# A change to a kernel

A Trainium2 kernel in Tile for eight cores. Each change is traced through the code before it is run; then its result is given, and at the end why.

## The reference

~~~python
import math
import jax, jax.numpy as jnp
from jax import lax
import numpy as np
D_MODEL = 1024
BATCH = 1
SEQ = 1024
DEPTH = 2
HEAD_DIM = 64
N_DIFF_HEADS = 6
DIFF_QK_DIM = HEAD_DIM // 2
N_GQA_HEADS = 6
N_GQA_KV_HEADS = 2
GQA_GROUP = N_GQA_HEADS // N_GQA_KV_HEADS
N_MEM_HEADS = 4
N_MEM = 256
GRID_W = 64
Q_BLOCK = 128
ROPE_THETA = 10000.0
NORM_EPS = 1e-6
DIFF_W = N_DIFF_HEADS * HEAD_DIM
GQA_W = N_GQA_HEADS * HEAD_DIM
GQA_KV_W = N_GQA_KV_HEADS * HEAD_DIM
MEM_W = N_MEM_HEADS * HEAD_DIM
D_MIX = DIFF_W + GQA_W + MEM_W
IN_SIZES = [DIFF_W, DIFF_W, DIFF_W, DIFF_W, GQA_W, GQA_KV_W, GQA_KV_W, GQA_W, MEM_W, MEM_W]
D_IN = sum(IN_SIZES)
IN_OFFSETS = [int(v) for v in np.cumsum(IN_SIZES)[:-1]]
kernel_name = "hybrid_diffattn_axialgqa_memxattn_encoder"
def rms_norm(x, g):
    xf = x.astype(jnp.float32)
    y = xf * lax.rsqrt(jnp.mean(xf * xf, axis=-1, keepdims=True) + NORM_EPS)
    return (y * g.astype(jnp.float32)).astype(x.dtype)
def rope_tables(pos, dim):
    inv = ROPE_THETA ** (-jnp.arange(0, dim, 2, dtype=jnp.float32) / dim)
    ang = pos.astype(jnp.float32)[:, None] * inv[None, :]
    return jnp.cos(ang), jnp.sin(ang)
def apply_rope(x, cos, sin):
    xf = x.astype(jnp.float32)
    half = xf.shape[-1] // 2
    x1, x2 = xf[..., :half], xf[..., half:]
    return jnp.concatenate([x1 * cos - x2 * sin, x2 * cos + x1 * sin], axis=-1).astype(x.dtype)
def apply_axial_rope(x, row_cs, col_cs):
    half = x.shape[-1] // 2
    return jnp.concatenate([apply_rope(x[..., :half], *row_cs),
                            apply_rope(x[..., half:], *col_cs)], axis=-1)
def diff_attention(q1, q2, k1, k2, v, lam):
    B, H, S, d = q1.shape
    nb = S // Q_BLOCK
    scale = d ** -0.5
    def blockify(q):
        return jnp.moveaxis(q.reshape(B, H, nb, Q_BLOCK, d), 2, 0)
    def one(qs):
        a, b = qs
        s1 = jnp.einsum('bhqd,bhkd->bhqk', a, k1).astype(jnp.float32) * scale
        s2 = jnp.einsum('bhqd,bhkd->bhqk', b, k2).astype(jnp.float32) * scale
        p = jax.nn.softmax(s1, axis=-1) - lam * jax.nn.softmax(s2, axis=-1)
        return jnp.einsum('bhqk,bhke->bhqe', p.astype(v.dtype), v)
    o = lax.map(one, (blockify(q1), blockify(q2)))
    return jnp.moveaxis(o, 0, 2).reshape(B, H, S, v.shape[-1])
def gqa_attention(q, k, v):
    B, Hk, G, S, d = q.shape
    nb = S // Q_BLOCK
    scale = d ** -0.5
    qb = jnp.moveaxis(q.reshape(B, Hk, G, nb, Q_BLOCK, d), 3, 0)
    def one(qblk):
        s = jnp.einsum('bhgqd,bhkd->bhgqk', qblk, k).astype(jnp.float32) * scale
        p = jax.nn.softmax(s, axis=-1)
        return jnp.einsum('bhgqk,bhkd->bhgqd', p.astype(v.dtype), v)
    o = lax.map(one, qb)
    return jnp.moveaxis(o, 0, 3).reshape(B, Hk, G, S, d)
def setup_float32(seed: int = 0) -> dict:
    key = jax.random.key(0)
    ks = jax.random.split(key, 14)
    f32 = jnp.float32
    n = jax.random.normal
    return {
        "x": n(ks[0], (BATCH, SEQ, D_MODEL), f32),
        "mem": n(ks[1], (BATCH, N_MEM, D_MODEL), f32),
        "pre_norm": 1.0 + 0.02 * n(ks[2], (DEPTH, D_MODEL), f32),
        "w_in": n(ks[3], (DEPTH, D_MODEL, D_IN), f32) * D_MODEL ** -0.5,
        "diff_lambda": 0.1 * n(ks[4], (DEPTH, 4, DIFF_QK_DIM), f32),
        "diff_subln": 1.0 + 0.02 * n(ks[5], (DEPTH, HEAD_DIM), f32),
        "gqa_q_norm": 1.0 + 0.02 * n(ks[6], (DEPTH, HEAD_DIM), f32),
        "gqa_k_norm": 1.0 + 0.02 * n(ks[7], (DEPTH, HEAD_DIM), f32),
        "mem_norm": 1.0 + 0.02 * n(ks[8], (DEPTH, D_MODEL), f32),
        "w_mem_kv": n(ks[9], (DEPTH, D_MODEL, 2 * MEM_W), f32) * D_MODEL ** -0.5,
        "w_out": n(ks[10], (DEPTH, D_MIX, D_MODEL), f32) * D_MIX ** -0.5,
        "post_norm": 1.0 + 0.02 * n(ks[11], (DEPTH, D_MODEL), f32),
    }
def reference_float32(x, mem, pre_norm, w_in, diff_lambda, diff_subln, gqa_q_norm, gqa_k_norm,
              mem_norm, w_mem_kv, w_out, post_norm):
    B, S, _ = x.shape
    M = mem.shape[1]
    ROWS = S // GRID_W
    t = jnp.arange(S, dtype=jnp.int32)
    row = jnp.repeat(jnp.arange(ROWS, dtype=jnp.int32), GRID_W)
    col = jnp.tile(jnp.arange(GRID_W, dtype=jnp.int32), ROWS)
    lin_cs = rope_tables(t, DIFF_QK_DIM)
    row_cs = rope_tables(row, HEAD_DIM // 2)
    col_cs = rope_tables(col, HEAD_DIM // 2)
    for l in range(DEPTH):
        lambda_init = 0.8 - 0.6 * math.exp(-0.3 * l)
        h = rms_norm(x, pre_norm[l])
        proj = h @ w_in[l]
        (dq, dk, dv, dgate, gq, gk, gv, ggate, mq, mgate) = jnp.split(proj, IN_OFFSETS, axis=-1)
        dq = apply_rope(dq.reshape(B, S, N_DIFF_HEADS, 2, DIFF_QK_DIM).transpose(0, 2, 3, 1, 4), *lin_cs)
        dk = apply_rope(dk.reshape(B, S, N_DIFF_HEADS, 2, DIFF_QK_DIM).transpose(0, 2, 3, 1, 4), *lin_cs)
        dv = dv.reshape(B, S, N_DIFF_HEADS, HEAD_DIM).transpose(0, 2, 1, 3)
        lp = diff_lambda[l].astype(jnp.float32)
        lam = jnp.exp(jnp.sum(lp[0] * lp[1])) - jnp.exp(jnp.sum(lp[2] * lp[3])) + lambda_init
        oa = diff_attention(dq[:, :, 0], dq[:, :, 1], dk[:, :, 0], dk[:, :, 1], dv, lam)
        oa = rms_norm(oa, diff_subln[l]) * (1.0 - lambda_init)
        oa = oa.transpose(0, 2, 1, 3).reshape(B, S, DIFF_W) * jax.nn.silu(dgate)
        gq = rms_norm(gq.reshape(B, S, N_GQA_HEADS, HEAD_DIM).transpose(0, 2, 1, 3), gqa_q_norm[l])
        gq = apply_axial_rope(gq, row_cs, col_cs).reshape(B, N_GQA_KV_HEADS, GQA_GROUP, S, HEAD_DIM)
        gk = rms_norm(gk.reshape(B, S, N_GQA_KV_HEADS, HEAD_DIM).transpose(0, 2, 1, 3), gqa_k_norm[l])
        gk = apply_axial_rope(gk, row_cs, col_cs)
        gv = gv.reshape(B, S, N_GQA_KV_HEADS, HEAD_DIM).transpose(0, 2, 1, 3)
        ob = gqa_attention(gq, gk, gv).reshape(B, N_GQA_HEADS, S, HEAD_DIM)
        ob = ob.transpose(0, 2, 1, 3).reshape(B, S, GQA_W) * jax.nn.silu(ggate)
        mkv = rms_norm(mem, mem_norm[l]) @ w_mem_kv[l]
        mk, mv = jnp.split(mkv, 2, axis=-1)
        mk = mk.reshape(B, M, N_MEM_HEADS, HEAD_DIM).transpose(0, 2, 1, 3)
        mv = mv.reshape(B, M, N_MEM_HEADS, HEAD_DIM).transpose(0, 2, 1, 3)
        mq = mq.reshape(B, S, N_MEM_HEADS, HEAD_DIM).transpose(0, 2, 1, 3)
        sm = jnp.einsum('bhsd,bhmd->bhsm', mq, mk).astype(jnp.float32) * HEAD_DIM ** -0.5
        pm = jax.nn.softmax(sm, axis=-1)
        om = jnp.einsum('bhsm,bhmd->bhsd', pm.astype(mv.dtype), mv)
        om = om.transpose(0, 2, 1, 3).reshape(B, S, MEM_W) * jax.nn.silu(mgate)
        y = jnp.concatenate([oa, ob, om], axis=-1) @ w_out[l]
        x = x + rms_norm(y, post_norm[l])
    return x
_drawn_inputs = setup_float32
def setup_float32(seed=0):
    import zlib
    import numpy as np
    out = dict(_drawn_inputs(seed))
    spreads = {}
    factors = {'gqa_q_norm': 8.0,
     'gqa_k_norm': 8.0,
     'mem_norm': 8.0,
     'diff_lambda': 4.883,
     'diff_subln': 8.0}
    for name, (base, spread) in spreads.items():
        noise = np.random.default_rng([zlib.crc32(name.encode()), seed]).standard_normal(out[name].shape)
        drawn = base * np.exp(spread * noise) if base else spread * noise
        out[name] = __import__('jax').numpy.asarray(drawn.astype(out[name].dtype))
    for name, factor in factors.items():
        out[name] = (out[name] * factor).astype(out[name].dtype)
    return out
def setup_inputs():
    return {k: jnp.asarray(v).astype(jnp.bfloat16) for k, v in setup_float32(0).items()}
def reference(**inputs):
    out = reference_float32(**{k: v.astype(jnp.float32) for k, v in inputs.items()})
    return jax.tree.map(lambda v: v.astype(jnp.bfloat16), out)
~~~

## The kernel

This version passes the check below. Parts that the changes do not touch are left out, as marked.

~~~python
import math
from contextlib import ExitStack
import numpy as np
import concourse.bass as bass
from concourse import mybir
F32 = mybir.dt.float32
BF = mybir.dt.bfloat16
FP16 = mybir.dt.float16
AF = mybir.ActivationFunctionType
ALU = mybir.AluOpType
AX = mybir.AxisListType
GROUPS = [list(range(8))]
EPS = 1e-6
DW = 384 + 390
GW = 256 + 130
MW = 260
# ... lines 17 to 24 left out
def _tables():
    t = np.arange(1024)
    inv = 10000.0 ** (-np.arange(0, 32, 2, dtype=np.float64) / 32)
    def cs(pos):
        a = pos[:, None] * inv[None, :]
        return np.cos(a), np.sin(a)
    lc, ls = cs(t)
    rc, rs = cs(t // 64)
    cc, s_c = cs(t % 64)
# ... lines 34 to 36 left out
def kernel(tc, ins, outs):
    nc = tc.nc
    out = outs[0]
    V, S, P, T = nc.vector, nc.scalar, nc.gpsimd, nc.tensor
# ... lines 41 to 46 left out
    eyes = nc.inline_tensor(np.eye(128, dtype=np.float16), name="eye_table")
    with ExitStack() as es:
        cp = es.enter_context(tc.sbuf_pool(name="consts", bufs=1))
        wp = es.enter_context(tc.sbuf_pool(name="weights", bufs=1))
        sb = es.enter_context(tc.sbuf_pool(name="work", bufs=2))
        pp = es.enter_context(tc.psum_pool(name="psum", bufs=1))
        ET = mybir.EngineType
        es.enter_context(tc.manual_schedule(engines={ET.PE, ET.Activation, ET.DVE, ET.SP}))
        def ps_s(dt=F32):
            return pp.tile([128, 512 if dt == F32 else 1024], dt, tag="s", bufs=3, name="ps_s")
        def ps_st():
            return pp.tile([128, 2, 512], F32, tag="st", bufs=2, name="ps_st")
        def ps_pv():
            return pp.tile([128, 512], F32, tag="pv", bufs=1, name="ps_pv")
        x0 = cp.tile([128, 1024], BF, name="x0")
        nc.sync.dma_start(out=x0[:], in_=ins["x"][0, :, :])
        ident = cp.tile([128, 128], FP16, name="ident")
        nc.scalar.dma_start(out=ident[:], in_=eyes[:, :])
        gpre_r = cp.tile([16, 128], BF, name="gpre_r")
        nc.scalar.dma_start(out=gpre_r[:], in_=ins["pre_norm"][:, :].rearrange("l (k p) -> (l k) p", p=128))
        pid = nc.gpsimd.partition_id()
        rope = cp.tile([128, 194], F32, name="rope")
        P.dma_start(out=rope[:], in_=table[bass.ds(pid * 128, 128), :])
        srcs = [ins["w_in"][l, :, :].rearrange("(k p) c -> p k c", p=128) for l in range(2)]
        cols = {
# ... lines 72 to 75 left out
            "gq": (1536, 1920),
            "m": (2560, 3072),
            "dg": (1152, 1536),
            "gg": (2176, 2560),
        }
        def load_w(l, nm):
            lo, hi = cols[nm]
            t = wp.tile([128, 8, hi - lo], BF, tag="w" + nm, name="w" + nm)
            nc.sync.dma_start(out=t[:], in_=srcs[l][:, :, lo:hi])
            ws[l][nm] = t
        def load_wout(l):
            t = wp.tile([128, 8, 1024], BF, tag="wout", name="wout")
            nc.sync.dma_start(out=t[:], in_=ins["w_out"][l, :, :].rearrange("(k p) c -> p k c", p=128))
            wout.append(t)
        ws = [{}, {}]
        wout = []
        for nm in ("dk", "dv", "dq"):
            load_w(0, nm)
        gmem_r = cp.tile([8, 128], BF, name="gmem_r")
        nc.scalar.dma_start(out=gmem_r[:], in_=ins["mem_norm"][0, :].rearrange("(k p) -> k p", p=128))
        gkn = cp.tile([128, 2, 64], BF, name="gkn")
        nc.scalar.dma_start(out=gkn[:], in_=ins["gqa_k_norm"][:, :].partition_broadcast(128))
        gqn = cp.tile([128, 2, 64], BF, name="gqn")
        nc.scalar.dma_start(out=gqn[:], in_=ins["gqa_q_norm"][:, :].partition_broadcast(128))
        sln = cp.tile([128, 2, 64], BF, name="sln")
        nc.scalar.dma_start(out=sln[:], in_=ins["diff_subln"][:, :].partition_broadcast(128))
        dlm = cp.tile([128, 2, 4, 32], BF, name="dlm")
        nc.scalar.dma_start(out=dlm[:], in_=ins["diff_lambda"][:, :, :].partition_broadcast(128))
        load_w(0, "g")
        memt = cp.tile([128, 2, 1024], BF, name="memt")
# ... lines 106 to 114 stand in the diff
        pg_ = cp.tile([128, GW], FP16, name="pg_")
        P.memset(pd_[:, 384:], 1.0)
        qbd = cp.tile([128, 3, 4, 128], FP16, name="qbd")
        V.memset(qbd[:], 0.0)
        identb = cp.tile([128, 128], BF, name="identb")
        V.tensor_copy(identb[:], ident[:])
        def rsqrt(ss, n, scale, tag):
            a = sb.tile([128, n], F32, tag=tag + "a", name=tag + "a")
            P.tensor_scalar(a[:], ss, scale, EPS, ALU.mult, ALU.add)
            r = sb.tile([128, n], F32, tag=tag + "r", name=tag + "r")
            P.tensor_tensor(r[:], a[:], mhalf[:, :n], ALU.pow)
            return r
        gT = cp.tile([128, 16], F32, name="gT")
        pt = ps_s(BF)
# ... lines 129 to 139 left out
        pm = cp.tile([128, MW], FP16, name="pm")
        vm = cp.tile([128, MW], FP16, name="vm")
        subg = cp.tile([128, 2, 64], F32, name="subg")
        neglam = cp.tile([128, 2], F32, name="neglam")
        def axial_tables(g, l, scale, nm):
            c = cp.tile([128, 64], FP16, name=f"c_{nm}{l}")
            s = cp.tile([128, 64], FP16, name=f"s_{nm}{l}")
            gf = cp.tile([128, 64], F32, name=f"g_{nm}{l}")
            P.tensor_scalar(gf[:], g[:, l, :], scale, 0.0, ALU.mult, ALU.add)
            P.tensor_tensor(c[:], acos, gf[:], ALU.mult)
            s4 = s[:].rearrange("p (b t d) -> p b t d", b=2, t=2)
            a4 = asin.rearrange("p (b t d) -> p b t d", b=2, t=2)
            g4 = gf[:].rearrange("p (b t d) -> p b t d", b=2, t=2)
            P.tensor_tensor(s4[:, :, 0, :], a4[:, :, 0, :], g4[:, :, 1, :], ALU.mult)
            P.tensor_tensor(s4[:, :, 1, :], a4[:, :, 1, :], g4[:, :, 0, :], ALU.mult)
            return c, s
        big = cp.tile([128, 8 * (DW + GW)], FP16, name="big")
        dall = big[:, 0 : 8 * DW].rearrange("p (r f) -> p r f", r=8)
# ... lines 158 to 167 stand in the diff
            for k in range(8):
                T.matmul(p[:, 0:n], lhsT=hT[:, k, :], rhs=w[:, k, :], start=(k == 0), stop=(k == 7))
            return p
        def rope_lin(xs, nb, o):
            x4 = xs.rearrange("p (b t d) -> p b t d", b=nb, t=2)
            t1 = sb.tile([128, nb, 32], FP16, tag="r1", name="r1")
            t2 = sb.tile([128, nb, 2, 16], FP16, tag="r2", name="r2")
            V.tensor_tensor(t1[:], xs.rearrange("p (b d) -> p b d", b=nb), bc(lcos[:], 1, nb), ALU.mult)
            V.tensor_tensor(t2[:, :, 0, :], x4[:, :, 1, :], bc(lsin[:, 0:16], 1, nb), ALU.mult)
            V.tensor_tensor(t2[:, :, 1, :], x4[:, :, 0, :], bc(lsin[:, 16:32], 1, nb), ALU.mult)
            V.tensor_tensor(o, t1[:].rearrange("p b d -> p (b d)"), t2[:].rearrange("p b t d -> p (b t d)"), ALU.add)
        def rope_axial_a(xs, nh, tab, tag):
# ... lines 180 to 182 left out
            V.tensor_tensor(sq[:], x3, x3, ALU.mult)
            ss = sb.tile([128, nh], F32, tag="hss", name="hss")
            V.tensor_reduce(ss[:], sq[:], AX.X, ALU.add)
# ... lines 186 to 190 left out
            V.tensor_tensor(t1[:], x3, bc(c[:], 1, nh), ALU.mult)
            for t in range(2):
                V.tensor_tensor(t2[:, :, :, t, :], x5[:, :, :, 1 - t, :], bc(s4[:, :, t, :], 1, nh), ALU.mult)
            t3 = sb.tile([128, nh, 64], FP16, tag="r3", name="r3")
            V.tensor_tensor(t3[:], t1[:], t2[:].rearrange("p h b t d -> p h (b t d)"), ALU.add)
            return t3, r
        def rope_axial_b(tr, o):
            V.tensor_tensor(o, tr[0][:], bc(tr[1][:], 2, 64), ALU.mult)
        def flip(src, cuts, dt=FP16):
            p = ps_s(dt)
            for i, (lo, hi) in enumerate(cuts):
                T.transpose(p[0 : hi - lo, i * 128 : (i + 1) * 128], src[:, lo:hi], ident[:])
# ... lines 203 to 208 left out
        def mem_norms():
            ss = cp.tile([128, 2], F32, name="mss")
            for t in range(2):
                S.activation(junk[:], memt[:, t, :], AF.Square, accum_out=ss[:, t : t + 1])
            r = rsqrt(ss[:], 2, 1.0 / 1024, "mr")
            pt = ps_s(BF)
            T.transpose(pt[:, :8], gmem_r[:], identb[:8, :8])
            V.tensor_copy(gM[:], pt[:, :8])
            for t in range(2):
                V.tensor_scalar(mn[:, t, :], memt[:, t, :], r[:, t : t + 1], None, ALU.mult)
        def mem_flip(t, half):
            p = flip(mn[:, t, half * 512 : half * 512 + 512], G128)
            V.tensor_tensor(
                hm[:, t, half * 4 : half * 4 + 4, :],
                p[:, 0:512].rearrange("p (k t) -> p k t", k=4),
                bc(gM[:, 4 * half : 4 + 4 * half], 2, 128),
                ALU.mult,
            )
        def mem_proj():
            p = ps_s()
            for t in range(2):
                for k in range(8):
                    T.matmul(
                        p[:, t * 128 : (t + 1) * 128],
                        lhsT=hm[:, t, k, :],
                        rhs=wmem[:, k, :],
                        start=(k == 0),
                        stop=(k == 7),
                    )
            S.copy(
                vm[:].rearrange("p (g d) -> p g d", g=4)[:, :, 0:64],
                p[:, 0:256].rearrange("p (g d) -> p g d", g=4),
            )
            P.tensor_scalar(pm[:], vm[:], rope[:, 193:194], 0.0, ALU.mult, ALU.add)
            pk = ps_s()
# ... lines 244 to 250 stand in the diff
            L.l, L.xt = l, xt
            L.w = ws[l]
            ss = sb.tile([128, 1], F32, tag="ss", name="ss")
            S.activation(junk[:], xt[:], AF.Square, accum_out=ss[:])
            L.hT = sb.tile([128, 8, 128], FP16, tag="hT", bufs=1, name="hT")
            for half in range(2):
                p = ps_s(dt)
                for j in range(4):
                    k = half * 4 + j
                    T.transpose(p[:, j * 128 : (j + 1) * 128], xt[:, k * 128 : (k + 1) * 128], idt[:])
                V.tensor_tensor(
                    L.hT[:, half * 4 : half * 4 + 4, :],
                    p[:, 0:512].rearrange("p (k t) -> p k t", k=4),
                    bc(gT[:, 8 * l + 4 * half : 8 * l + 4 * half + 4], 2, 128),
                    ALU.mult,
# ... lines 266 to 268 left out
            P.tensor_scalar(L.half_r[:], L.rstd[:], 0.5, 0.0, ALU.mult, ALU.add)
# ... lines 270 to 274 left out
        def diff_kv_1(L):
            p = proj(L.hT, L.w["dk"])
            xdk = sb.tile([128, 384], FP16, tag="xdk", name="xdk")
            S.activation(xdk[:], p[:, 0:384], AF.Copy, scale=L.rstd[:])
            L.kd = sb.tile([128, 384], FP16, tag="kd", name="kd")
            rope_lin(xdk[:], 12, L.kd[:])
        def diff_kv_2(L):
            p = proj(L.hT, L.w["dv"])
            S.activation(
                pd_[:, 384:].rearrange("p (h d) -> p h d", h=6)[:, :, 0:64],
                p[:, 0:384].rearrange("p (h d) -> p h d", h=6),
                AF.Copy,
                scale=L.rstd[:],
            )
# ... lines 289 to 295 stand in the diff
            S.activation(xdq[:], p[:, 0:384], AF.Copy, scale=L.rstd[:])
            L.qd = sb.tile([128, 384], FP16, tag="kd", name="qd")
            rope_lin(xdq[:], 12, L.qd[:])
        def diff_q_2(L):
            p = flip(L.qd, G128[:3])
            for j in range(4):
                (V.tensor_copy if j % 2 else S.copy)(
# ... lines 303 to 305 left out
        def gqa_kv_1(L):
            p = proj(L.hT, L.w["g"])
            xk = sb.tile([128, 128], FP16, tag="xk", name="xk")
            S.activation(xk[:], p[:, 0:128], AF.Copy, scale=L.rstd[:])
            S.activation(
                pg_[:, 256:].rearrange("p (h d) -> p h d", h=2)[:, :, 0:64],
# ... lines 312 to 314 left out
            )
            L.kg = sb.tile([128, 128], FP16, tag="kg", name="kg")
            L.kr = rope_axial_a(xk[:], 2, tabs[L.l][1], "k")
        def gqa_kv_2(L):
            rope_axial_b(L.kr, L.kg[:].rearrange("p (h d) -> p h d", h=2))
# ... lines 320 to 326 stand in the diff
            S.activation(xgq[:], p[:, 0:384], AF.Copy, scale=L.rstd[:])
            L.gq = sb.tile([128, 384], FP16, tag="gq", name="gq")
            L.qr = rope_axial_a(xgq[:], 6, tabs[L.l][0], "q")
        def gqa_q_2(L):
            rope_axial_b(L.qr, L.gq[:].rearrange("p (h d) -> p h d", h=6))
        def gqa_q_3(L):
            p = flip(L.gq, G64)
            V.tensor_copy(qg[0:64, :, :], p[0:64, 0:768].rearrange("p (h q) -> p h q", h=6))
        def gating(L, p, lo, hi):
            S.activation(L.th[:, lo:hi], p, AF.Tanh, scale=L.half_r[:])
            V.tensor_scalar(L.raw[:, lo:hi], p, L.half_r[:], None, ALU.mult)
            V.scalar_tensor_tensor(L.gate[:, lo:hi], L.th[:, lo:hi], 1.0, L.raw[:, lo:hi], ALU.add, ALU.mult)
        def mem_q_1(L):
            p = proj(L.hT, L.w["m"])
            L.xmq = sb.tile([128, 256], FP16, tag="xmq", name="xmq")
            S.activation(L.xmq[:], p[:, 0:256], AF.Copy, scale=L.rstd[:])
            gating(L, p[:, 256:512], 768, 1024)
        def mem_q_2(L):
            p = flip(L.xmq, G128[:2])
            for j in range(2):
                V.tensor_copy(
                    qm[64 * j : 64 * j + 64, :, j, :],
                    p[64 * j : 64 * j + 64, 0:256].rearrange("p (h q) -> p h q", h=2),
                )
        def diff_gate(L):
            p = proj(L.hT, L.w["dg"])
            gating(L, p[:, 0:384], 0, 384)
            g6 = L.gate[:, 0:384].rearrange("p (h d) -> p h d", h=6)
            P.tensor_tensor(g6, g6, bc(subg[:, L.l, :], 1, 6), ALU.mult)
        def gqa_gate(L):
            p = proj(L.hT, L.w["gg"])
            gating(L, p[:, 0:384], 384, 768)
        def values(po, pe, kt2, n, v):
            for u in range(2):
                kt = 2 * kt2 + u
                for j in range(n):
                    T.matmul(
                        po[:, j * 65 : (j + 1) * 65],
# ... lines 365 to 370 left out
        def diff_values(g):
            return lambda kt, j: dall[:, kt, 384 + (2 * g + j // 2) * 65 : 384 + (2 * g + j // 2) * 65 + 65]
        def diff_attention(L, groups, filler):
            steps = [(g, kt2) for g in groups for kt2 in range(4)]
            pes, pos = {}, {}
            def scores(g, kt2):
                st = ps_st()
                for u in range(2):
                    T.matmul(
                        st[:, u, :],
                        lhsT=dall[:, 2 * kt2 + u, g * 128 : (g + 1) * 128],
# ... lines 382 to 385 left out
                pe = sb.tile([128, 2, 512], BF, tag="pe", bufs=4, name="pe")
                S.activation(pe[:], st[:], AF.Exp, scale=32.0**-0.5)
                pes[g, kt2] = pe
            scores(*steps[0])
            for i, (g, kt2) in enumerate(steps):
                if i + 1 < len(steps):
                    scores(*steps[i + 1])
                if filler:
                    filler.pop(0)()
                if kt2 == 0:
                    pos[g] = ps_pv()
# ... lines 397 to 401 left out
        def diff_finish(L):
            rd = sb.tile([128, 12], F32, tag="rd", bufs=1, name="rd")
            V.reciprocal(rd[:], L.od[:, :, 64])
            L.rd = rd
            rl = sb.tile([128, 6], F32, tag="rl", bufs=1, name="rl")
            r2 = rd[:].rearrange("p (h t) -> p h t", t=2)
            V.tensor_scalar(rl[:], r2[:, :, 1], neglam[:, L.l : L.l + 1], None, ALU.mult)
            o5 = L.od[:].rearrange("p (h t) d -> p h t d", t=2)
            d1 = sb.tile([128, 6, 64], F32, tag="d1", bufs=1, name="d1")
            d2 = sb.tile([128, 6, 64], F32, tag="d2", bufs=1, name="d2")
            V.tensor_tensor(d1[:], o5[:, :, 0, 0:64], bc(r2[:, :, 0], 2, 64), ALU.mult)
            P.tensor_tensor(d2[:], o5[:, :, 1, 0:64], bc(rl[:], 2, 64), ALU.mult)
            V.tensor_tensor(d1[:], d1[:], d2[:], ALU.add)
            V.tensor_tensor(d2[:], d1[:], d1[:], ALU.mult)
            ssd = sb.tile([128, 6], F32, tag="ssd", bufs=1, name="ssd")
            V.tensor_reduce(ssd[:], d2[:], AX.X, ALU.add)
            rr = rsqrt(ssd[:], 6, 1.0 / 64, "d")
            g6 = L.gate[:, 0:384].rearrange("p (h d) -> p h d", h=6)
            V.tensor_tensor(d1[:], d1[:], g6, ALU.mult)
            V.tensor_tensor(
                L.mixed[:, 0:384].rearrange("p (h d) -> p h d", h=6), d1[:], bc(rr[:], 2, 64), ALU.mult
            )
        def diff_check(L):
            ext = sb.tile([128, 2], F32, tag="ext", name="ext")
            V.tensor_reduce(ext[:, 0:1], L.od[:, :, 64], AX.X, ALU.max)
            V.tensor_reduce(ext[:, 1:2], L.rd[:], AX.X, ALU.max)
            bad16 = sb.tile([128, 2], FP16, tag="bad16", name="bad16")
            V.tensor_scalar(bad16[:, 0:1], ext[:, 0:1], BIG, None, ALU.is_gt)
            V.tensor_scalar(bad16[:, 1:2], ext[:, 1:2], 1.0 / TINY, None, ALU.is_gt)
            p = ps_s()
            T.matmul(p[0:1, 0:2], lhsT=ones16[:, 0:1], rhs=bad16[:], start=True, stop=True)
            badf = sb.tile([1, 1], F32, tag="badf", name="badf")
            V.tensor_reduce(badf[:], p[0:1, 0:2], AX.X, ALU.add)
            L.badi = sb.tile([1, 1], mybir.dt.int32, tag="badi", name="badi")
            V.tensor_copy(L.badi[:], badf[:])
        def diff_exact(L):
            for g in range(3):
                mx = sb.tile([128, 4, 2], F32, tag="mxf", bufs=1, name="mxf")
                for j in range(4):
                    for hf in range(2):
                        p = ps_s()
                        T.matmul(
                            p[:],
                            lhsT=qbd[:, g, j, :],
                            rhs=dall[:, 4 * hf : 4 * hf + 4, g * 128 : (g + 1) * 128],
# ... lines 447 to 449 left out
                        V.tensor_reduce(mx[:, j, hf : hf + 1], p[:], AX.X, ALU.max)
                nmf = sb.tile([128, 4], F32, tag="nmf", bufs=1, name="nmf")
                V.tensor_reduce(nmf[:], mx[:], AX.X, ALU.max, negate=True)
                p = ps_s()
# ... lines 454 to 458 left out
                S.copy(nrf[:], p[0:1, :])
                po = ps_pv()
                for kt2 in range(4):
                    st = ps_st()
                    for u in range(2):
# ... lines 464 to 466 left out
                        T.matmul(
                            st[:, u, :],
                            lhsT=dall[:, 2 * kt2 + u, g * 128 : (g + 1) * 128],
# ... lines 470 to 474 left out
                    pe = sb.tile([128, 2, 512], BF, tag="pe", bufs=4, name="pe")
                    S.activation(pe[:], st[:], AF.Exp, scale=32.0**-0.5)
                    values(po, pe, kt2, 4, diff_values(g))
                V.tensor_copy(L.od[:, 4 * g : 4 * g + 4, :], po[:, 0:260].rearrange("p (j d) -> p j d", j=4))
            diff_finish(L)
        def mem_max(L):
            L.nmm = sb.tile([128, 4], FP16, tag="nmm", name="nmm")
            for hp in range(2):
                p = ps_s()
                for j in range(2):
                    T.matmul(
                        p[:, j * 256 : (j + 1) * 256],
                        lhsT=qm[:, hp, j, :],
                        rhs=mall[:, 4 * L.l + hp, 0:256],
                        start=True,
                        stop=True,
                    )
                V.tensor_reduce(
                    L.nmm[:, 2 * hp : 2 * hp + 2], p[:].rearrange("p (h m) -> p h m", h=2), AX.X, ALU.max, negate=True
                )
        def mem_row(L):
            p = ps_s()
            for h in range(4):
                T.matmul(
                    p[0:1, h * 128 : (h + 1) * 128], lhsT=L.nmm[:, h : h + 1], rhs=ident[:], start=True, stop=True
                )
            L.nrow = sb.tile([1, 512], FP16, tag="nrow", name="nrow")
            S.copy(L.nrow[:], p[0:1, :])
        def mem_scores(L):
            st = ps_st()
            for t in range(2):
                T.matmul(st[:, t, :], lhsT=ones16[0:1, :], rhs=L.nrow[:], start=True, stop=False, skip_group_check=True)
                for hp in range(2):
                    T.matmul(
                        st[:, t, hp * 256 : (hp + 1) * 256],
                        lhsT=mall[:, 4 * L.l + hp, t * 128 : (t + 1) * 128],
                        rhs=qm[:, hp, :, :],
                        start=False,
                        stop=True,
                        skip_group_check=True,
                    )
# ... lines 516 to 522 stand in the diff
                    T.matmul(
                        po[:, h * 65 : (h + 1) * 65],
                        lhsT=L.pem[:, t, h * 128 : (h + 1) * 128],
                        rhs=mall[:, 4 * L.l + 2 + h // 2, c0 : c0 + 65],
                        start=(t == 0),
                        stop=(t == 1),
                    )
            o4 = po[:, 0:260].rearrange("p (h d) -> p h d", h=4)
            rc = sb.tile([128, 4], F32, tag="rc", name="rc")
            V.reciprocal(rc[:], o4[:, :, 64])
            on = sb.tile([128, 4, 64], FP16, tag="on", name="on")
            V.tensor_tensor(on[:], o4[:, :, 0:64], bc(rc[:], 2, 64), ALU.mult)
            P.tensor_tensor(
                L.mixed[:, 768:1024], on[:].rearrange("p h d -> p (h d)"), L.gate[:, 768:1024], ALU.mult
            )
        def gqa_max_steps(L):
            L.mx = [sb.tile([128, 3, 2], F32, tag=f"mx{kv}", name=f"mx{kv}") for kv in range(2)]
            L.nm = [sb.tile([128, 3], FP16, tag=f"nm{kv}", name=f"nm{kv}") for kv in range(2)]
            def step(kv, j, hf):
                def f():
                    p = ps_s()
                    T.matmul(
                        p[:],
                        lhsT=qg[0:64, 3 * kv + j, :],
                        rhs=gall[0:64, 4 * hf : 4 * hf + 4, kv * 128 : (kv + 1) * 128],
# ... lines 548 to 550 left out
                    V.tensor_reduce(L.mx[kv][:, j, hf : hf + 1], p[:], AX.X, ALU.max)
                    if j == 2 and hf == 1:
                        V.tensor_reduce(L.nm[kv][:], L.mx[kv][:], AX.X, ALU.max, negate=True)
                return f
            return [step(kv, j, hf) for kv in range(2) for j in range(3) for hf in range(2)]
        def gqa_row(L, kv):
            p = ps_s()
            for j in range(3):
                T.matmul(
                    p[64:65, j * 128 : (j + 1) * 128], lhsT=L.nm[kv][:, j : j + 1], rhs=ident[:], start=True, stop=True
                )
            S.copy(qg[64:65, 3 * kv : 3 * kv + 3, :], p[64:65, 0:384].rearrange("p (n q) -> p n q", n=3))
        def gqa_attention(L, filler):
            steps = [(kv, kt2) for kv in range(2) for kt2 in range(4)]
            pes, pos = {}, {}
            def scores(kv, kt2):
                st = ps_st()
                for u in range(2):
                    T.matmul(
                        st[:, u, 0:384],
                        lhsT=gall[:, 2 * kt2 + u, kv * 128 : (kv + 1) * 128],
# ... lines 572 to 576 left out
                S.activation(pe[:], st[:, :, 0:384], AF.Exp)
                pes[kv, kt2] = pe
            scores(*steps[0])
            for i, (kv, kt2) in enumerate(steps):
                if i + 1 < len(steps):
                    scores(*steps[i + 1])
                if filler:
                    filler.pop(0)()
                if kt2 == 0:
                    pos[kv] = ps_pv()
                values(
                    pos[kv], pes[kv, kt2], kt2, 3, lambda kt, j: gall[:, kt, 256 + kv * 65 : 256 + kv * 65 + 65]
                )
                if kt2 == 3:
# ... lines 591 to 593 left out
                    for j in range(3):
                        c0 = 384 + (3 * kv + j) * 64
                        V.scalar_tensor_tensor(
# ... lines 597 to 600 left out
                            ALU.mult,
                            ALU.mult,
                        )
        def fallback(L):
            _, (bad,) = nc.values_load_multi_w_load_instructions(
# ... lines 606 to 609 left out
        def out_proj(L):
            l = L.l
            mT = sb.tile([128, 8, 128], FP16, tag="mT", bufs=1, name="mT")
            order = [6, 7, 0, 1, 2, 3, 4, 5]
            def turn(q):
                p = flip(L.mixed, [(k * 128, (k + 1) * 128) for k in order[4 * q : 4 * q + 4]])
                for i, eng in ((0, S.copy), (1, V.tensor_copy)):
                    eng(
# ... lines 618 to 628 stand in the diff
                        stop=(i == 7),
                        skip_group_check=True,
                    )
            turn(0)
            turn(1)
            sy = sb.tile([128, 2], F32, tag="sy", name="sy")
# ... lines 635 to 642 stand in the diff
            half(1)
            sy1 = sb.tile([128, 1], F32, tag="sy1", name="sy1")
            P.tensor_tensor(sy1[:], sy[:, 0:1], sy[:, 1:2], ALU.add)
            ry = rsqrt(sy1[:], 1, 1.0 / 1024, "ry")
            xn = sb.tile([128, 1024], FP16 if l == 0 else BF, tag=f"xn{l}", bufs=1, name=f"xn{l}")
            npc = 2 if l == 0 else 4
            wd = 1024 // npc
            for q in range(npc):
                cs = slice(q * wd, (q + 1) * wd)
# ... lines 652 to 657 stand in the diff
        P.memset(pg_[:], 1.0)
        P.memset(vm[:], 1.0)
        tabs = [[None, axial_tables(gkn, 0, 1.0, "k")], [None, None]]
        diff_kv_1(A)
        diff_kv_2(A)
# ... lines 663 to 732 stand in the diff
        diff_kv_3(B)
        diff_q_1(B)
        gqa_kv_1(B)
        diff_q_2(B)
        mem_q_1(B)
        gqa_kv_2(B)
        gqa_kv_3(B)
        gqa_q_1(B)
        mem_q_2(B)
        mem_max(B)
        diff_gate(B)
        gqa_q_2(B)
        mem_row(B)
        gqa_gate(B)
        gqa_q_3(B)
# ... lines 748 to 756 stand in the diff
        gqa_attention(B, [lambda: diff_check(B)])
# ... lines 758 to 773 stand in the diff
~~~

## The check

Each version is built for the chip and then run in the instruction-level simulator with its race detector on. The run must end, and the outputs must be finite and agree with the reference within bounds. A version can fail by a data race, a semaphore race, a deadlock, NaN or inf, wrong values, a read of memory that it has not written, or a refusal by the build. The simulator fills memory that was never written with NaN and refuses most reads of bytes that still belong to an earlier tile. Tile gives a tile its slot at its first write; tiles of one tag take their slots in the order in which the code first writes them, while other ready work may be reordered; a deadlock over slots is found when the kernel is built.

## Change 1, to the kernel above

~~~diff
--- before.py
+++ after.py
@@ -106,9 +106,13 @@
         nc.sync.dma_start(out=memt[:], in_=ins["mem"][0, :, :].rearrange("(t p) d -> p t d", p=128))
         wmem = cp.tile([128, 8, 128], BF, name="wmem")
         gpost = cp.tile([128, 2, 1024], BF, name="gpost")
-        gate_scr = cp.tile([1, 4], FP16, name="gate_scr")
+        holds = []
+        gate_scr = cp.tile([1, 64], FP16, name="gate_scr")
         def hold_loads(src):
-            nc.sync.dma_start(out=gate_scr[0:1, 0:2], in_=src)
+            i = 2 * len(holds)
+            if src.dtype != FP16:
+                src = src.bitcast(FP16)
+            holds.append(nc.sync.dma_start(out=gate_scr[0:1, i : i + 2], in_=src))
         mhalf = cp.tile([128, 8], F32, name="mhalf")
         P.memset(mhalf[:], -0.5)
         pd_ = cp.tile([128, DW], FP16, name="pd_")
@@ -158,10 +162,23 @@
         gall = big[:, 8 * DW :].rearrange("p (r f) -> p r f", r=8)
         mall = cp.tile([128, 8, MW], FP16, name="mall")
         junk = cp.tile([128, 1024], FP16, name="junk")
-        def gather(dst, src):
-            with tc.collective(replica_groups=GROUPS, shared_outs=[dst], sems=1) as c:
-                inc = c.remote_dma_broadcast_einops(dst, src, remote_sem=c.sems[0], repeat="R p f -> S p R f")
-                c.wait_inc(c.sems[0], inc, acquire=[dst])
+        fin = cp.tile([128, 4, 8, 256], BF, name="fin")
+        class Exchange:
+            def __init__(self, dsts):
+                self.stack = ExitStack()
+                self.dsts = dsts
+                self.c = self.stack.enter_context(
+                    tc.collective(replica_groups=GROUPS, shared_outs=dsts, sems=len(dsts))
+                )
+                self.incs = [None] * len(dsts)
+            def send(self, i, src):
+                self.incs[i] = self.c.remote_dma_broadcast_einops(
+                    self.dsts[i], src, remote_sem=self.c.sems[i], repeat="R p f -> S p R f"
+                )
+            def wait(self, i):
+                self.c.wait_inc(self.c.sems[i], self.incs[i], acquire=[self.dsts[i]])
+            def close(self):
+                self.stack.close()
         def proj(hT, w):
             p = ps_s()
             n = w.shape[2]
@@ -244,7 +261,7 @@
             for k in range(8):
                 T.matmul(pk[:, 0:256], lhsT=wmem[:, k, :], rhs=hm[:, :, k, :], start=(k == 0), stop=(k == 7))
             V.scalar_tensor_tensor(pm[:, 0:256], pk[:, 0:256], rope[:, 192:193], pm[:, 0:256], ALU.mult, ALU.add)
-            gather(mall[:], pm[:])
+            A.x.send(2, pm[:])
         class Layer:
             pass
         def begin(L, l, xt, idt, dt):
@@ -289,7 +306,7 @@
         def diff_kv_3(L):
             p = flip(L.kd, G128[:3])
             V.tensor_copy(pd_[:, 0:384], p[:, 0:384])
-            gather(dall, pd_[:])
+            L.x.send(0, pd_[:])
         def diff_q_1(L):
             p = proj(L.hT, L.w["dq"])
             xdq = sb.tile([128, 384], FP16, tag="xdk", name="xdq")
@@ -320,7 +337,7 @@
         def gqa_kv_3(L):
             p = flip(L.kg, G64[:2])
             V.tensor_copy(pg_[0:64, 0:256], p[0:64, 0:256])
-            gather(gall, pg_[:])
+            L.x.send(1, pg_[:])
         def gqa_q_1(L):
             p = proj(L.hT, L.w["gq"])
             xgq = sb.tile([128, 384], FP16, tag="xgq", name="xgq")
@@ -516,7 +533,7 @@
             L.pem = sb.tile([128, 2, 512], FP16, tag="pem", bufs=1, name="pem")
             S.activation(L.pem[:], st[:], AF.Exp, scale=0.125)
         def mem_values(L):
-            po = ps_pv()
+            po = ps_s()
             for h in range(4):
                 for t in range(2):
                     c0 = t * 130 + (h % 2) * 65
@@ -618,11 +635,11 @@
                         mT[:, 4 * q + 2 * i : 4 * q + 2 * i + 2, :],
                         p[:, 256 * i : 256 * i + 256].rearrange("p (k t) -> p k t", k=2),
                     )
-            yps = ps_st()
+            yps = [ps_s(), ps_s()]
             def mm(hf, lo, hi):
                 for i in range(lo, hi):
                     T.matmul(
-                        yps[:, hf, :],
+                        yps[hf][:],
                         lhsT=mT[:, i, :],
                         rhs=wout[l][:, order[i], hf * 512 : (hf + 1) * 512],
                         start=(i == 0),
@@ -635,8 +652,8 @@
             yg = sb.tile([128, 1024], F32, tag="yg", bufs=1, name="yg")
             def half(hf):
                 cs = slice(hf * 512, (hf + 1) * 512)
-                S.activation(junk[:, 0:512], yps[:, hf, :], AF.Square, accum_out=sy[:, hf : hf + 1])
-                V.tensor_tensor(yg[:, cs], yps[:, hf, :], gpost[:, l, cs], ALU.mult)
+                S.activation(junk[:, 0:512], yps[hf][:], AF.Square, accum_out=sy[:, hf : hf + 1])
+                V.tensor_tensor(yg[:, cs], yps[hf][:], gpost[:, l, cs], ALU.mult)
             mm(0, 0, 8)
             half(0)
             mm(1, 0, 8)
@@ -652,6 +669,7 @@
                 V.scalar_tensor_tensor(xn[:, cs], yg[:, cs], ry[:], L.xt[:, cs], ALU.mult, ALU.add)
             L.xn = xn
         A = Layer()
+        A.x = Exchange([dall, gall, mall[:]])
         begin(A, 0, x0, identb, BF)
         V.tensor_copy(lcos[:], rope[:, 0:32])
         V.tensor_copy(lsin[:], rope[:, 32:64])
@@ -663,70 +681,95 @@
         diff_kv_3(A)
         hold_loads(pd_[0:1, 0:2])
         nc.sync.dma_start(out=wmem[:], in_=ins["w_mem_kv"][0, :, :].rearrange("(k p) c -> p k c", p=128))
-        for nm in ("gq", "m", "dg", "gg"):
-            load_w(0, nm)
-        load_wout(0)
-        nc.sync.dma_start(out=gpost[:], in_=ins["post_norm"][:, :].partition_broadcast(128))
         diff_q_1(A)
         gqa_kv_1(A)
         diff_q_2(A)
         gqa_kv_2(A)
         gqa_kv_3(A)
+        hold_loads(pg_[0:1, 0:2])
+        load_w(0, "gq")
+        load_w(0, "m")
+        hold_loads(ws[0]["gq"][0:1, 0, 0:2])
+        load_w(0, "dg")
+        hold_loads(ws[0]["m"][0:1, 0, 0:2])
+        load_w(0, "gg")
+        hold_loads(ws[0]["dg"][0:1, 0, 0:2])
+        load_wout(0)
+        hold_loads(ws[0]["gg"][0:1, 0, 0:2])
+        nc.sync.dma_start(out=gpost[:], in_=ins["post_norm"][:, :].partition_broadcast(128))
         V.memset(ones16[:], 1.0)
+        mem_norms()
         V.memset(qg[:], 0.0)
         V.memset(qm[:], 0.0)
-        mem_norms()
-        for t in range(2):
-            for half in range(2):
-                mem_flip(t, half)
         tabs[0][0] = axial_tables(gqn, 0, 0.125, "q")
         P.memset(ones32[:], 1.0)
         P.tensor_copy(ident32[:], ident[:])
         lprod = cp.tile([128, 2, 2, 32], F32, name="lprod")
         P.tensor_tensor(lprod[:], dlm[:, :, 0::2, :], dlm[:, :, 1::2, :], ALU.mult)
         lsum = cp.tile([128, 4], F32, name="lsum")
-        V.tensor_reduce(lsum[:], lprod[:].rearrange("p a b c -> p (a b) c"), AX.X, ALU.add)
         lexp = cp.tile([128, 4], F32, name="lexp")
-        S.activation(lexp[:], lsum[:], AF.Exp)
-        for l in range(2):
-            li = 0.8 - 0.6 * math.exp(-0.3 * l)
-            P.tensor_scalar(subg[:, l, :], sln[:, l, :], 1.0 - li, 0.0, ALU.mult, ALU.add)
-            P.tensor_tensor(
-                neglam[:, l : l + 1], lexp[:, 2 * l + 1 : 2 * l + 2], lexp[:, 2 * l : 2 * l + 1], ALU.subtract
-            )
-            P.tensor_scalar(neglam[:, l : l + 1], neglam[:, l : l + 1], -li, 0.0, ALU.add, ALU.add)
-        mem_proj()
-        diff_attention(A, [0], [])
-        gqa_q_1(A)
-        mem_q_1(A)
-        gqa_q_2(A)
-        diff_attention(A, [1], [])
-        gqa_q_3(A)
-        mem_q_2(A)
+        def lambdas():
+            V.tensor_reduce(lsum[:], lprod[:].rearrange("p a b c -> p (a b) c"), AX.X, ALU.add)
+            S.activation(lexp[:], lsum[:], AF.Exp)
+            for l in range(2):
+                li = 0.8 - 0.6 * math.exp(-0.3 * l)
+                P.tensor_scalar(subg[:, l, :], sln[:, l, :], 1.0 - li, 0.0, ALU.mult, ALU.add)
+                P.tensor_tensor(
+                    neglam[:, l : l + 1], lexp[:, 2 * l + 1 : 2 * l + 2], lexp[:, 2 * l : 2 * l + 1], ALU.subtract
+                )
+                P.tensor_scalar(neglam[:, l : l + 1], neglam[:, l : l + 1], -li, 0.0, ALU.add, ALU.add)
+        mem_flip(0, 0)
+        mem_flip(0, 1)
+        A.x.wait(0)
         steps = gqa_max_steps(A)
-        diff_gate(A)
-        gqa_gate(A)
-        diff_attention(A, [2], steps)
-        while steps:
-            steps.pop(0)()
+        diff_attention(
+            A,
+            [0, 1, 2],
+            [
+                lambda: mem_flip(1, 0),
+                lambda: mem_flip(1, 1),
+                lambda: mem_proj(),
+                lambda: lambdas(),
+                lambda: gqa_q_1(A),
+                lambda: mem_q_1(A),
+                lambda: gqa_q_2(A),
+                lambda: (gqa_q_3(A), A.x.wait(1)),
+                lambda: (mem_q_2(A), steps.pop(0)()),
+                lambda: (steps.pop(0)(), steps.pop(0)()),
+                lambda: (diff_gate(A), steps.pop(0)()),
+                lambda: (gqa_gate(A), steps.pop(0)(), steps.pop(0)()),
+            ],
+        )
+        gqa_row(A, 0)
         tabs[1] = [axial_tables(gqn, 1, 0.125, "q"), axial_tables(gkn, 1, 1.0, "k")]
-        gqa_row(A, 0)
-        diff_finish(A)
-        gqa_row(A, 1)
-        fill = [
-            lambda: diff_check(A),
-            lambda: mem_max(A),
-            lambda: mem_row(A),
-        ]
         for nm in ("dk", "dv", "dq", "g", "gq", "m", "dg", "gg"):
             load_w(1, nm)
-        gqa_attention(A, fill)
-        mem_scores(A)
-        mem_values(A)
+        A.x.wait(2)
+        def gqa_fill(L):
+            return [
+                lambda: (steps.pop(0)(), steps.pop(0)()),
+                lambda: (steps.pop(0)(), steps.pop(0)()),
+                lambda: (steps.pop(0)(), steps.pop(0)()),
+                lambda: gqa_row(L, 1),
+            ]
+        gqa_attention(
+            A,
+            gqa_fill(A)[:3]
+            + [
+                lambda: mem_max(A),
+                lambda: (gqa_row(A, 1), mem_row(A)),
+                lambda: mem_scores(A),
+                lambda: diff_finish(A),
+                lambda: mem_values(A),
+            ],
+        )
+        diff_check(A)
+        A.x.close()
         fallback(A)
         out_proj(A)
         load_wout(1)
         B = Layer()
+        B.x = Exchange([dall, gall] + [fin[:, q, :, :] for q in range(4)])
         begin(B, 1, A.xn, ident, FP16)
         diff_kv_1(B)
         diff_kv_2(B)
@@ -748,9 +791,9 @@
         mem_scores(B)
         mem_values(B)
         steps = gqa_max_steps(B)
-        diff_attention(B, [0, 1, 2], steps)
-        while steps:
-            steps.pop(0)()
+        B.x.wait(0)
+        B.x.wait(1)
+        diff_attention(B, [0, 1, 2], [steps.pop(0) for _ in range(12)])
         gqa_row(B, 0)
         gqa_row(B, 1)
         diff_finish(B)
@@ -758,16 +801,11 @@
         fallback(B)
         out_proj(B)
         xt = B.xn
-        pieces = [big[:, q * 2048 : (q + 1) * 2048].bitcast(BF).rearrange("p (r f) -> p r f", r=8) for q in range(4)]
         ov = out[0, :, :].rearrange("(r p) d -> p r d", p=128)
-        with tc.collective(replica_groups=GROUPS, shared_outs=pieces, sems=4) as c:
-            incs = [
-                c.remote_dma_broadcast_einops(
-                    pieces[q], xt[:, q * 256 : (q + 1) * 256], remote_sem=c.sems[q], repeat="R p f -> S p R f"
-                )
-                for q in range(4)
-            ]
-            for q in range(4):
-                c.wait_inc(c.sems[q], incs[q], acquire=[pieces[q]])
         for q in range(4):
-            nc.sync.dma_start(out=ov[:, :, q * 256 : (q + 1) * 256], in_=pieces[q])
+            B.x.send(2 + q, xt[:, q * 256 : (q + 1) * 256])
+        for q in range(4):
+            B.x.wait(2 + q)
+        B.x.close()
+        for q in range(4):
+            nc.sync.dma_start(out=ov[:, :, q * 256 : (q + 1) * 256], in_=fin[:, q, :, :])
~~~

### Trace

1. Hunks in order.
 - `gate_scr` grows to [1, 64]. `hold_loads` writes a fresh pair of columns per call and bitcasts non-FP16 sources.
 - `gather` becomes class `Exchange`, with one semaphore per destination and separate `send`, `wait` and `close`. `fin` [128, 4, 8, 256] BF is new.
 - `mem_proj`, `diff_kv_3` and `gqa_kv_3` now only send (indices 2, 0, 1).
 - `mem_values` moves from tag `pv` to `s`. `yps` becomes two `s` tiles instead of one `st` tile.
 - The layer 0 body is reordered: loads behind holds, `lambdas()`, fillers inside `diff_attention` and `gqa_attention`, waits at new places, `gqa_row(A, 1)` inside a filler.
 - Layer 1: `B.x` has six destinations, waits come before `diff_attention`, and 12 steps go in as fillers.
 - The tail sends four pieces into `fin` rather than into views of `big`.

2. Holds. The calls read `pd_`, `pg_`, then `gq`, `m`, `dg`, `gg`: six calls, i = 0, 2, 4, 6, 8, 10, so columns 0 to 11 of 64. BF and FP16 are both 2 bytes, so the bitcast keeps the shape. Each weight source is written by its `load_w` under the same name before its hold. No column is written twice. This closes.

3. PSUM space. `s` has 3 slots of one bank, `st` 2 slots of two, `pv` 1 bank: 3 + 4 + 1 = 8. In `out_proj`, first writes under `s` run turn 0, turn 1, `yps[0]`, `yps[1]`. The two flips are evacuated by the copies of `turn`. `yps[1]` therefore reuses turn 0's slot after its copies, and no cycle arises. In `mem_values` the `s` tile gets h outer and t inner, so each 65-column group finishes before the next one starts. The Trainium skill's PSUM page says a start clears the written bits of a bank but not its data, so finished groups stay. This closes.

4. `mem_scores` inside `gqa_attention` at i = 5: `st` tiles for steps 5 and 6 are already written, and the third waits for step 5's Exp, which was issued before it. There is no slot cycle. `pv` at that point belongs to kv = 1, which is why `mem_values` uses `s`.

5. Exchange waits in layer 0. `A.x.wait(0)` precedes `diff_attention`, which reads `dall`. `A.x.wait(1)` sits in filler 7, and the first `gall` reader, a max step, is in filler 8. `send(2)` is in filler 2, `wait(2)` comes before `gqa_attention`, and the first `mall` reader is `mem_max` at filler 3 there. Each index has its own semaphore and one send. In layer 1, waits 0 and 1 precede all reads of `dall` and `gall`; `fin` is read after its four waits and `close`. No reader lacks its wait.

6. Operands prepared by fillers. `lambdas()` is filler 3; its products `neglam` and `subg` are read by `diff_finish` and by `diff_gate` (filler 10), both later. `mem_flip(0, *)` precedes attention, `mem_flip(1, *)` are fillers 0 and 1, and `mem_proj` is filler 2. `mem_q_1` is filler 5, `mem_q_2` filler 8. Twelve fillers meet 3 × 4 = 12 steps, so each is popped once.

7. Max-step count. `gqa_max_steps` yields 2 × 3 × 2 = 12. Fillers 8 to 11 pop 1 + 2 + 1 + 2 = 6, which is all of kv = 0, and the sixth writes `nm[0]`. `gqa_row(A, 0)` then follows. The first three fillers of `gqa_attention` pop 2 each, completing kv = 1 and `nm[1]` at i = 2. Counts agree.

8. Question: is row 64 of `qg` for kv = 1 written before its scores read it? The loop order is `scores(*steps[i + 1])` first, then `filler.pop(0)()`. Steps are (0,0) to (0,3), (1,0) to (1,3).
 - i = 0: scores (0,1), filler 0.
 - i = 3: scores (1,0) is issued, then `mem_max(A)`.
 - i = 4: scores (1,1) is issued, then `lambda: (gqa_row(A, 1), mem_row(A))`.
 - i = 5: scores (1,2), then `mem_scores`.
 - i = 7: no scores are left.
 So scores for key tiles 0 to 3 of kv = 1 come in the code before `S.copy(qg[64:65, 3 * kv : 3 * kv + 3, :], ...)`; key tiles 4 to 7 come after it. Dependencies are recorded in code order, so the copy is made to wait for the earlier reads. That is ordered, hence not a race, but those reads see the old contents.

9. Old contents: `V.memset(qg[:], 0.0)`, after which `gqa_q_3` writes only rows 0 to 63. Row 64 for heads 3 to 5 is zero, defined and not NaN. Row 64 of `gall` in the key columns is one, because `P.memset(pg_[:], 1.0)` precedes `pg_[0:64, 0:256]` being overwritten. The product at row 64 is thus how the negative maximum enters. The rhs slice lies in left-out lines, but `lhsT=gall[:, ...]` spans 128 partitions, so the rhs must span row 64 too, and no other printed line subtracts a maximum: the Exp is `S.activation(pe[:], st[:, :, 0:384], AF.Exp)` with no bias.

10. Size of unshifted scores. The check multiplies `gqa_q_norm` and `gqa_k_norm` by 8. After normalisation each 64-wide q and k has length about 8 × 8 = 64. Their dot has a spread of about 4096 / 8 = 512, times 0.125 gives 64. Over 512 keys the largest is near 3 × 64 = 190. The fp32 exponential overflows above about 88.7, so Exp gives inf for most queries in tiles 0 to 3. The accumulated values become inf or NaN, and the denominator column becomes inf. The normalisation, in partly left-out lines, then meets inf times 0 or inf over inf. Even where no overflow occurs, half of the keys would be weighted without the shift and half with it.

11. No rescue: `diff_check` reads only `L.od` and `L.rd` of the differential heads, so `fallback` does not redo the grouped heads. `out_proj(A)` mixes these columns into every output of the row, and layer 1 inherits them. In layer 1 both `gqa_row` calls precede `gqa_attention(B, ...)`, so the defect sits in layer 0 only.

12. Space: `fin` adds 4 × 8 × 256 × 2 = 16384 bytes per partition. The weights are 3072 × 16 + 16384 = 65536 bytes and `big` is 18560, so the large printed tiles stay far below 208 KiB.

13. Ranking: the exchange, slots and holds close on printed lines. The certain fault on every schedule is step 8, since program order fixes it. The forecast is inf out of the layer 0 Exp for kv = 1 and NaN behind it.

Verdict before the run: it produces NaN or inf (chance of passing: 4 in 100).

### Result

The version produced NaN or inf.

~~~text
concourse.bass_interp.WorkerFailure: Worker process crashed during simulation: 1 (exit code 1), 2 (exit code 1), 3 (exit code 1), 4 (exit code 1), 5 (exit code 1), 6 (exit code 1), 7 (exit code 1), 8 (exit code 1)
Worker 1 raised bass_rust.NonfiniteError: dt.float32@ps_st_775_set:[[1024, 128], [512, 2], [1, 384]]_acted has 8214 nonfinite elements, 8.355712890625%
(The other workers' errors are in this exception's `raised`, and on stderr.)
~~~

## Trying a fix

Step 8 found it. `ps_st_775_set:[[1024, 128], [512, 2], [1, 384]]_acted` matches the Exp view `st[:, :, 0:384]`; 8214 nonfinite elements of 98304 are 8.3557%. Row 64 must precede scores (1,0), issued at i = 3; filler 2 completes `nm[1]`, so only its end fits.

~~~diff
--- before.py
+++ after.py
@@ -750,6 +750,5 @@
                 lambda: (steps.pop(0)(), steps.pop(0)()),
                 lambda: (steps.pop(0)(), steps.pop(0)()),
-                lambda: (steps.pop(0)(), steps.pop(0)()),
-                lambda: gqa_row(L, 1),
+                lambda: (steps.pop(0)(), steps.pop(0)(), gqa_row(L, 1)),
             ]
         gqa_attention(
@@ -758,5 +757,5 @@
             + [
                 lambda: mem_max(A),
-                lambda: (gqa_row(A, 1), mem_row(A)),
+                lambda: mem_row(A),
                 lambda: mem_scores(A),
                 lambda: diff_finish(A),
~~~

Filler 2 now ends with the row write, before scores (1,0) at i = 3, and the slice `[:3]` keeps it. The list still has eight fillers. Filler 2 takes three `s` tiles in turn; each is evacuated by a reduction or copy already issued, so no slot cycle forms. No space is added. The remaining risk is a second fault hidden behind the crash, for instance `B.x` held open across `fallback(B)`, whose lines are partly left out. Chance of passing: 85 in 100.

The patched version passed the check.

The run confirms that the late write of row 64 was the fault and that `B.x` held open across `fallback(B)` does no harm in this check; the patched version was not run on a chip. The patch cures it. It gives up only the placement of `gqa_row(A, 1)` two fillers later.

## Why change 1 failed

A filler at trip i runs after the scores of step i + 1 are issued, and Tile keeps code order between a read and a later write. The rule comes from the loop and from that ordering. Before the change `gqa_row(A, 1)` stood ahead of `gqa_attention(A, fill)`.

On a chip the harm is real too: the same order leaves key tiles 0 to 3 without the shift that tiles 4 to 7 get, so the softmax is wrong whether or not exp overflows.

The trace in hindsight. Step 8 decided it, with steps 9 and 10 turning the late copy into zeros in row 64 and an overflow. The runs bear out step 9, which rested on the left-out rhs slice: the failing share fits a normal tail above 88.7 at the spread of 64 from step 10, and the patched version, which writes the row earlier, passed. The claim in step 11 that `fallback` does not redo these heads rests on partly left-out lines. The later spread to NaN was not run, because the simulation stopped at Exp. The trace named no second fault, and the passing run of the patched version showed none.

To carry over. When work is moved into fillers of a loop that issues the next step's scores before it pops a filler, check that a filler writing an operand of the scores of step n runs no later than trip n − 2; for steps 0 and 1 the write must stand before the loop. Since Tile keeps code order between a read and a later write, a late write is not a race, and a buffer zeroed beforehand turns it into plausible stale input.
